# A change to a kernel

A Trainium2 kernel in raw Bass. Each change is traced through the code before it is run; then its result is given, and at the end why.

## The inputs

From the reference program:

~~~python
D_MODEL = 1024
BATCH = 1
SEQ = 512
DEPTH = 2
N_A_LAYERS = DEPTH // 2
N_B_LAYERS = DEPTH - N_A_LAYERS
CONV_KERNEL = 31
HEAD_DIM = 64
N_HEADS = D_MODEL // HEAD_DIM
DILATED_GROUPS = ((128, 1), (512, 4), (2048, 16))
N_DGROUPS = len(DILATED_GROUPS)
GROUP_WIDTH = N_HEADS * HEAD_DIM
BLOCK = 128
ROPE_THETA = 10000.0
N_EXPERT_GROUPS = 4
EXPERTS_PER_GROUP = 4
N_EXPERTS = N_EXPERT_GROUPS * EXPERTS_PER_GROUP
TOP_K_INNER = 2
D_EXPERT = D_MODEL // 2
EPS = 1e-6
kernel_name = "yoco_conformer_dilated_attn_hmoe"
_drawn_inputs = setup_inputs
def setup_inputs(seed: int = 0) -> dict:
    key = jax.random.key(seed)
    ks = jax.random.split(key, 24)
    f32 = jnp.float32
    D = D_MODEL
    def nrm(k, shape, fan_in):
        return jax.random.normal(k, shape, f32) * (fan_in ** -0.5)
    def gain(k, shape):
        return 1.0 + 0.05 * jax.random.normal(k, shape, f32)
    def bias(k, shape):
        return 0.02 * jax.random.normal(k, shape, f32)
    return {
        "x": jax.random.normal(ks[0], (BATCH, SEQ, D), f32),
        "a_norm": gain(ks[1], (N_A_LAYERS, D)),
        "a_w_in": nrm(ks[2], (N_A_LAYERS, D, 2 * D), D),
        "a_b_in": bias(ks[3], (N_A_LAYERS, 2 * D)),
        "a_w_dw": nrm(ks[4], (N_A_LAYERS, CONV_KERNEL, D), CONV_KERNEL),
        "a_b_dw": bias(ks[5], (N_A_LAYERS, D)),
        "a_ln_g": gain(ks[6], (N_A_LAYERS, D)),
        "a_ln_b": bias(ks[7], (N_A_LAYERS, D)),
        "a_w_out": nrm(ks[8], (N_A_LAYERS, D, D), D),
        "a_b_out": bias(ks[9], (N_A_LAYERS, D)),
        "kv_norm": gain(ks[10], (D,)),
        "w_kv": nrm(ks[11], (D, 2 * N_DGROUPS * GROUP_WIDTH), D),
        "b_norm": gain(ks[12], (N_B_LAYERS, D)),
        "b_w_q": nrm(ks[13], (N_B_LAYERS, D, N_DGROUPS * GROUP_WIDTH), D),
        "b_w_o": nrm(ks[14], (N_B_LAYERS, GROUP_WIDTH, D), GROUP_WIDTH),
        "ffn_norm": gain(ks[15], (DEPTH, D)),
        "router_group": nrm(ks[16], (DEPTH, D, N_EXPERT_GROUPS), D),
        "router_expert": nrm(ks[17], (DEPTH, N_EXPERT_GROUPS, D, EXPERTS_PER_GROUP), D),
        "w_gate": nrm(ks[18], (DEPTH, N_EXPERTS, D, D_EXPERT), D),
        "w_up": nrm(ks[19], (DEPTH, N_EXPERTS, D, D_EXPERT), D),
        "w_down": nrm(ks[20], (DEPTH, N_EXPERTS, D_EXPERT, D), D_EXPERT),
        "final_norm": gain(ks[21], (D,)),
    }
def setup_inputs(seed=0):
    import zlib
    import numpy as np
    out = dict(_drawn_inputs(seed))
    spreads = {}
    factors = {'kv_norm': 3.571, 'b_norm': 8.0}
    for name, (base, spread) in spreads.items():
        noise = np.random.default_rng([zlib.crc32(name.encode()), seed]).standard_normal(out[name].shape)
        drawn = base * np.exp(spread * noise) if base else spread * noise
        out[name] = __import__('jax').numpy.asarray(drawn.astype(out[name].dtype))
    for name, factor in factors.items():
        out[name] = (out[name] * factor).astype(out[name].dtype)
    return out
~~~

## The kernel

This version passes the check below. Parts that the changes do not touch are left out, as marked.

~~~python
from contextlib import ExitStack
import concourse.bass as bass
from concourse import mybir
ALU = mybir.AluOpType
ACT = mybir.ActivationFunctionType
AX = mybir.AxisListType.X
F32 = mybir.dt.float32
F32R = mybir.dt.float32r
BF16 = mybir.dt.bfloat16
U16 = mybir.dt.uint16
U32 = mybir.dt.uint32
I32 = mybir.dt.int32
P = 128
D = 1024
T = 512
NT = T // P
KT = D // P
CONV = 31
PAD = CONV - 1
HEAD = 64
NP_HEADS = D // HEAD // 2
NG = 3
E = 16
EG = 4
F = 512
FT = F // P
EPS = 1e-6
MAXC = T // P
XB = 8
SLOTS = E + XB
NOWHERE = 8 * T
BIG = 1e30
NU = 3
PH = 4
CB = P // PH
TP = T // PH
LAGS = (CONV + PH - 2) // PH + 1
BY_TAPS = (0, 2, 4)
BY_BANDS = (1, 3, 5, 6, 7)
KV_ORDER = ([(1, 0), (0, 0), (1, 1), (1, 2), (0, 1)] + [(1, kt) for kt in range(3, KT)]
            + [(0, kt) for kt in range(2, KT)])
V_NORM = {"a": 0, "f0": 8, "kv": 16, "q": 24, "f1": 32}
NORM_COLS = 40
PREV, OWN, PHASE, OWN_T, PREV_T, PHASE_T = range(6)
C_BIN, C_BDW, C_LNG, C_LNB, C_ONE, C_TAP, C_WDW = 0, 16, 48, 56, 64, 96, 192
CONV_COLS = C_WDW + len(BY_BANDS) * PH * LAGS * PH
class Steps:
    def __init__(self, eng, sem):
        self.eng, self.sem, self.n, self.base = eng, sem, 0, 0
    def mark(self, ins):
        ins.then_inc(self.sem, 1)
        self.n += 1
    def wait(self, back=0):
        self.eng.wait_ge(self.sem, self.base + self.n - back)
    def step(self, ins):
        self.mark(ins)
        self.wait()
    def enter(self, i, per):
        self.base = i * per + 0
        self.saved, self.per = self.n, per
    def leave(self, trips):
        assert self.n - self.saved == self.per, (self.n - self.saved, self.per)
        self.base = 0
        self.n = self.saved + self.per * trips
class Count:
    def __init__(self, sem, keys, per):
        self.sem = sem
        self.before = {k: sum(per[:i]) for i, k in enumerate(keys)}
    def at(self, key, n):
        return self.before[key] + n
def build_program(nc, a):
    x, out = a["x"], a["out"]
    xn_dram = [nc.dram_tensor(f"xn_dram{l}", (T, D), F32).ap() for l in range(2)]
    y_dram = [nc.dram_tensor(f"y_dram{l}", (2 * T, D), F32).ap() for l in range(2)]
    u_dram = nc.dram_tensor("u_dram", (KT, P, T), F32).ap()
    c_dram = nc.dram_tensor("c_dram", (KT, P, T), F32).ap()
    x_dram = nc.dram_tensor("x_dram", (T, D), F32).ap()
    with ExitStack() as ctx:
        def sb(name, shape, dt=F32):
            return ctx.enter_context(nc.sbuf_tensor(name, shape, dt))
        def sem(name):
            return ctx.enter_context(nc.semaphore(name))
        base = (nc.sbuf_base + 63) // 64 * 64
        def at(name, kib, shape, dt=F32):
            return nc.alloc_sbuf_tensor_at(name, shape, dt, offset=base + int(kib * 1024))
        X = at("X", 0, [P, NT, D])
        HT = at("HT", 16, [P, KT, T])
        HTQ = at("HTQ", 32, [P, KT, T])
        WR = at("WR", 48, [P, 6 * 4096])
        WO = at("WO", 144, [P, KT, D])
        SC = at("SC", 176, [P, 7680])
# ... lines 92 to 104 left out
        xgl = [at(f"xgl{b}", 168 + 4 * b, [P, KT, P], F32R) for b in range(2)]
        WOh, WOl = at("WOh", 112, [P, KT, D], F32R), at("WOl", 144, [P, KT, D], F32R)
        HTh, HTl = at("HTh", 16, [P, KT, T], F32R), at("HTl", 32, [P, KT, T], F32R)
        HQh, HQl = at("HQh", 48, [P, KT, T], F32R), at("HQl", 64, [P, KT, T], F32R)
# ... lines 109 to 111 left out
        KQ = at("KQ", 132, [P, 4, NG, T])
# ... lines 113 to 119 left out
        NM = at("NM", 202.5, [P, 16])
        vT = at("vT", 203.5, [P, T])
        PS = [ctx.enter_context(nc.psum_tensor(f"PS{b}", [P, 512], F32)) for b in range(8)]
# ... lines 123 to 126 left out
        def cut(buf, at, *dims):
            n = 1
            for d in dims:
                n *= d
            ap = buf[:, at:at + n]
            if len(dims) == 2:
                return ap.rearrange("p (a b) -> p a b", a=dims[0])
            if len(dims) == 3:
                return ap.rearrange("p (a b c) -> p a b c", a=dims[0], b=dims[1])
            if len(dims) == 4:
                return ap.rearrange("p (a b c d) -> p a b c d", a=dims[0], b=dims[1], c=dims[2])
            return ap
        XN = {"a": cut(HTQf, 0, NT, D), "f0": cut(HTQf, 0, NT, D), "f1": cut(HTQf, 0, NT, D),
# ... lines 140 to 143 left out
        SL = at("silu_t", 96, [P, KT, T])
# ... lines 145 to 150 left out
        W_U = LAGS - 1 + TP
# ... lines 152 to 180 left out
        def rs(*dims, dt=F32):
            nonlocal o
            n = 1
            for d in dims:
                n *= d
            ap = cut(HTQf, o, *dims)
            o += n
            return ap.bitcast(dt) if dt != F32 else ap
# ... lines 189 to 226 left out
        scol = [rs(1, dt=U32) for _ in range(2)]
        dcol = [rs(1, dt=U32) for _ in range(2)]
        ones48 = rs(MAXC - 1, E)
        limits = rs(MAXC + 1)
        xcols = rs(XB)
        tie_w = rs(EG)
        eidx = rs(E)
        assert o <= 4096
        o = 4096
        def ms(*dims, dt=F32):
            nonlocal o
            n = 1
            for d in dims:
                n *= d
            w = n * mybir.dt.size(dt) // 4
            ap = SC[:, o:o + w]
            o += w
            ap = ap.bitcast(dt) if dt != F32 else ap
            names = "abcd"[:len(dims)]
            return ap if len(dims) == 1 else ap.rearrange(f"p ({' '.join(names)}) -> p {' '.join(names)}", **dict(zip(names, dims)))
        seq_i, seq = ms(P, dt=I32), ms(P)
        part_i = ms(2 * NT, dt=I32)
        what = ms(2 * NT, 4)
        rk_hot = ms(2 * NT, P, dt=BF16)
        col_hot = ms(2 * NT, SLOTS)
        col_what = ms(2 * NT, 4, SLOTS, dt=BF16)
        found = ms(4, SLOTS)
        assert o <= 5632
        Kh = [KQ[:, h, :, :] for h in range(2)]
        Qh = [KQ[:, 2 + h, :, :] for h in range(2)]
        Pm = [Pm2[:, h * 1920:(h + 1) * 1920] for h in range(2)]
        masks_b = masks[:, :, :].bitcast(BF16)
        fin_g = cut(WR, 5 * 4096, D)
        x_in = [sem(f"x_in{n}") for n in range(NT)]
        const_in, cvec_in, bout_in, wout_in = sem("const_in"), sem("cvec_in"), sem("bout_in"), sem("wout_in")
        norms = ("a", "f0", "kv", "f1", "out")
        half = KT // 2
        sq_done = Count(sem("sq_done"), norms, [NT] * 5)
        eps_set = sem("eps_set")
        std_ready = Count(sem("std_ready"), norms, [NT] * 5)
        xn_ready = Count(sem("xn_ready"), norms, [NT] * 4 + [0])
        xT_ready = Count(sem("xT_ready"), norms, [KT] * 4 + [0])
        ht_act = Count(sem("ht_act"), norms, [KT, half, 2 * KT, half, 0])
        ht_dve = Count(sem("ht_dve"), norms, [KT, half, 2 * KT, half, 0])
        x_upd = Count(sem("x_upd"), norms, [0] + [NT] * 4)
        v_steps, p_steps = sem("v_steps"), sem("p_steps")
        win_in = [sem(f"win_in{b}") for b in range(2)]
        u_mm, sig_done, glu_done, conv_mm, yph_done = (sem(s) for s in ("u_mm", "sig_done", "glu_done", "conv_mm", "yph_done"))
        lead_done = Count(sem("lead_done"), ("w_in", "w_out"), [KT, KT])
        wil_done, taps_done = sem("wil_done"), sem("taps_done")
        ug_out, yph_out = sem("ug_out"), sem("yph_out")
        uph_in = [sem(f"uph_in{b}") for b in range(2)]
        conv_in = [sem(f"conv_in{b}") for b in range(2)]
        bout_added, mean_mm, ln_d, ln_sq, var_mm = (sem(s) for s in ("bout_added", "mean_mm", "ln_d", "ln_sq", "var_mm"))
        ln_n, silu_done, wout_mm = (sem(s) for s in ("ln_n", "silu_done", "wout_mm"))
        silu_lead, silu_trail = sem("silu_lead"), sem("silu_trail")
        conv_init = sem("conv_init")
        L2 = range(2)
        xn_stored = Count(sem("xn_stored"), L2, [NT * 16] * 2)
        rt_in = Count(sem("rt_in"), L2, [16] * 2)
        iota_done = Count(sem("iota_done"), L2, [4] * 2)
        src_ready = Count(sem("src_ready"), L2, [1] * 2)
        logit_mm = Count(sem("logit_mm"), L2, [1] * 2)
        gdiff = Count(sem("gdiff"), L2, [1] * 2)
        gexp_done = Count(sem("gexp_done"), L2, [2] * 2)
        both_ready = Count(sem("both_ready"), L2, [1] * 2)
        rank_mm = Count(sem("rank_mm"), L2, [1] * 2)
        routed = Count(sem("routed"), L2, [1] * 2)
        hot_ready = Count(sem("hot_ready"), L2, [1] * 2)
# ... lines 296 to 310 left out
        hidT_done = [sem(f"hidT_done{l}") for l in L2]
        y_done = [sem(f"y_done{l}") for l in L2]
        gh_done, gl_done, uh_done, ul_done, xh_done, xl_done, y_free = (
            [sem(f"{name}{l}") for l in L2] for name in ("gh_done", "gl_done", "uh_done", "ul_done", "xh_done", "xl_done", "y_free"))
        y_stored = [[sem(f"y_stored{l}{b}") for b in range(2)] for l in L2]
        y_back = [sem(f"y_back{n}") for n in range(NT)]
        att_const, masks_in = sem("att_const"), sem("masks_in")
        wu_raw = [sem(f"wu_raw{s}") for s in range(NU)]
        wh_done, wl_done, unit_mm, att_init = (sem(s) for s in ("wh_done", "wl_done", "unit_mm", "att_init"))
        pairs_done, row_done = sem("pairs_done"), sem("row_done")
        rope_ab_done, hi_done, oTh_done, oTl_done, x_spilled = (sem(s) for s in ("rope_ab_done", "hi_done", "oTh_done", "oTl_done", "x_spilled"))
        rope_done, v_done = (sem(s) for s in ("rope_done", "v_done"))
        s1_mm, max_done, row_mm, vT_done, v_mm = (sem(s) for s in ("s1_mm", "max_done", "row_mm", "vT_done", "v_mm"))
        s2_mm, exp_done, pv_mm, oT_done, wo_mm = (sem(s) for s in ("s2_mm", "exp_done", "pv_mm", "oT_done", "wo_mm"))
        fin_in, y_ready, out_stored = sem("fin_in"), sem("y_ready"), sem("out_stored")
        def in_phases(ap):
            return ap.rearrange("p (t s) -> p s t", s=PH)
        def turned(ap):
            return ap.rearrange("p (s t) -> p s t", s=PH)
        block = ctx.enter_context(nc.Block())
        @block.sync
        def _(sp):
            for n in range(NT):
                sp.dma_start(X[:, n, :], x[0, n * P:(n + 1) * P, :]).then_inc(x_in[n], 16)
            for b in range(2):
                sp.dma_start(w_in_sb[b].rearrange("p a b c -> p (a b c)"), a["w_in"][b]).then_inc(win_in[b], 16)
            def expert_load(l, j, b, dst, name, s):
                src = a[name][bass.ds(j, 1), :, :].rearrange("e p n -> (e p) n") if not isinstance(j, int) else a[name][j]
                sp.dma_start(dst[b].rearrange("p a b -> p (a b)"), src).then_inc(s[l][b], 16)
            for c in range(2, KT):
                sp.wait_ge(wil_done, c - 1)
                sp.dma_start(w_in_sb[c % 2].rearrange("p a b c -> p (a b c)"), a["w_in"][c]).then_inc(win_in[c % 2], 16)
            sp.wait_ge(u_mm, KT)
            sp.wait_ge(taps_done, len(BY_TAPS))
            sp.dma_start(WO[:, :, :], a["w_out"]).then_inc(wout_in, 16)
            sp.wait_ge(conv_in[0], (len(BY_BANDS) + 1) // 2 * PH * 16)
            expert_load(0, 0, 0, wg, "w_gate", wg_in)
            expert_load(0, 0, 0, wu, "w_up", wu_in)
            expert_load(0, 1, 1, wg, "w_gate", wg_in)
            sp.wait_ge(silu_trail, KT)
            expert_load(0, 1, 1, wu, "w_up", wu_in)
            def moe_sp(l):
                for n in range(NT):
                    sp.wait_ge(xn_ready.sem, xn_ready.at(f"f{l}", n + 1))
                    sp.dma_start(xn_dram[l][n * P:(n + 1) * P, :], XN[f"f{l}"][:, n, :]).then_inc(xn_stored.sem, 16)
                if l == 0:
                    sp.wait_ge(wout_mm, 2 * NT)
                    for b in range(2):
                        expert_load(0, b, b, wd, "w_down", wd_in)
                if l == 1:
                    for b in range(2):
                        expert_load(1, E + b, b, wg, "w_gate", wg_in)
                        expert_load(1, E + b, b, wu, "w_up", wu_in)
                    expert_load(1, E + 1, 1, wd, "w_down", wd_in)
                    expert_load(1, E, 0, wd, "w_down", wd_in)
                sp.wait_ge(routed.sem, routed.at(l, 1))
                last = sp.value_load(last_i[0:1, 0:1], min_val=E // 2 - 1, max_val=(E + XB) // 2 - 1)
                two = sp.value_load(two_i[0:1, 0:1], min_val=0, max_val=1)
                seconds = sp.value_load(two_i[0:1, 1:2], min_val=E // 2 * 16, max_val=(E + XB) // 2 * 16)
                before = sp.value_load(last_i[0:1, 1:2], min_val=E // 2 - 2, max_val=(E + XB) // 2 - 2)
                def expert_loads(i, bs, uses):
                    for b in bs:
                        j = sp.value_load(blk_e[0:1, bass.ds(2 * i + b, 1)], min_val=0, max_val=E - 1) + l * E
                        for dst, name, s, used in ((wg, "w_gate", wg_in, gate_mm), (wu, "w_up", wu_in, up_mm), (wd, "w_down", wd_in, down_mm)):
                            sp.wait_ge(used[l], uses + b)
                            expert_load(l, j, b, dst, name, s)
                with sp.Fori(1, last) as i:
                    expert_loads(i, (0, 1), 2 * i - 1)
                expert_loads(last, (0,), 2 * before + 1)
                with sp.If(two > 0):
                    expert_loads(last, (1,), 2 * before + 1)
# ... lines 382 to 387 left out
            def unit(src, s):
                sp.dma_start(wraw[:, s, :], src).then_inc(wu_raw[s], 16)
# ... lines 390 to 417 left out
        def _(pool):
# ... lines 419 to 424 left out
            for b in range(2):
                nc.gpsimd.memset(uph[b][:, :, 0:LAGS - 1], 0.0).then_inc(conv_init, 1)
            pool.wait_ge(bout_in, 16)
            pool.wait_ge(xn_ready.sem, xn_ready.at("a", NT))
            pool.wait_ge(ht_dve.sem, ht_dve.at("a", KT))
# ... lines 430 to 439 left out
                def gather(b, n):
                    nc.gpsimd.tensor_copy(scol[b], src_ids[:, bass.ds(2 * n + b, 1)]).then_inc(scol_done[l], 1)
                    if not isinstance(n, int) or n > 0:
                        pool.wait_ge(xgT_mm[l][b], n)
                    pool.wait_ge(scol_done[l], 2 * n + b + 1)
                    nc.gpsimd.tensor_tensor(idle[:, :], ident[:, 0:1], ident[:, 0:1], ALU.mult)
                    pool.indirect_dma_start(xg[b], None, xn_dram[l], bass.IndirectOffsetOnAxis(ap=scol[b], axis=0),
                                            bounds_check=T - 1, oob_is_err=False).then_inc(gathered[l][b], 16)
                def scatter(b, n):
                    nc.gpsimd.tensor_copy(dcol[b], slot_ids[:, bass.ds(2 * n + b, 1)]).then_inc(dcol_done[l], 1)
                    pool.wait_ge(y_done[l], 2 * n + (b + 2))
                    pool.wait_ge(dcol_done[l], 2 * n + (b + 1))
                    nc.gpsimd.tensor_tensor(idle[:, :], ident[:, 0:1], ident[:, 0:1], ALU.mult)
                    pool.indirect_dma_start(y_dram[l], bass.IndirectOffsetOnAxis(ap=dcol[b], axis=0), yst[b], None,
                                            bounds_check=2 * T - 1, oob_is_err=False).then_inc(y_stored[l][b], 16)
# ... lines 455 to 461 left out
                def stored(n):
                    for b in range(2):
                        pool.wait_ge(y_stored[l][b], n * 16)
                    nc.gpsimd.tensor_tensor(spare[:, 7:8], ident[:, 0:1], ident[:, 0:1], ALU.mult).then_inc(y_free[l], 1)
                def pair(i, more):
                    if not isinstance(i, int):
                        stored(i)
                    for b in range(2):
                        if more:
                            pool.wait_ge(gathered[l][b], (i + 2) * 16)
                            gather(b, i + 2)
                        scatter(b, i)
# ... lines 474 to 511 left out
        def _(act):
            act.dma_start(ident[:, :], a["ident"]).then_inc(const_in, 16)
            act.dma_start(vn[:, :], a["norm_vecs"]).then_inc(const_in, 16)
            act.dma_start(c16[:, :], a["c16"]).then_inc(const_in, 16)
            act.dma_start(cv, a["conv_vecs"]).then_inc(cvec_in, 16)
            act.dma_start(b_out_sb, a["b_out"].to_broadcast([P, D])).then_inc(bout_in, 16)
            act.dma_start(rt.rearrange("p a b -> p (a b)"), a["router"][0]).then_inc(rt_in.sem, 16)
            def norm_act(k):
                def square(n):
                    if k == "a":
                        act.wait_ge(x_in[n], 16)
                    else:
                        act.wait_ge(x_upd.sem, x_upd.at(k, n + 1))
                    nc.scalar.activation(XN[k][:, n, :], X[:, n, :], ACT.Square, accum_out=ss[:, n:n + 1]).then_inc(sq_done.sem, 1)
# ... lines 526 to 534 left out
                if k == "kv":
                    for s in range(2):
                        leading(s, 16, s, None)
                    for m, (q, kt) in enumerate(KV_ORDER):
# ... lines 539 to 543 left out
                        dst, v = (HQh, V_NORM["q"]) if q else (HTh, V_NORM["kv"])
                        nc.scalar.activation(dst[:, kt, :], PS[kt][:, :], ACT.Copy, scale=vn[:, v + kt:v + kt + 1]).then_inc(ht_act.sem, 1)
                    return
                if k == "a":
                    leading_in(0)
                    for kt in range(KT):
                        act.wait_ge(xT_ready.sem, xT_ready.at(k, kt + 1))
                        nc.scalar.activation(turned(HTh[:, kt, :]), in_phases(PS[kt][:, :]), ACT.Copy,
                                             scale=vn[:, V_NORM[k] + kt:V_NORM[k] + kt + 1]).then_inc(ht_act.sem, 1)
                    return
                for kt in range(KT):
                    if kt % 2 == 0:
                        act.wait_ge(xT_ready.sem, xT_ready.at(k, kt + 1))
                        nc.scalar.activation(HT[:, kt, :], PS[kt][:, :], ACT.Copy, scale=vn[:, V_NORM[k] + kt:V_NORM[k] + kt + 1]).then_inc(ht_act.sem, 1)
            def leading_in(c):
                act.wait_ge(win_in[c % 2], (c // 2 + 1) * 16)
                if c >= 2:
                    act.wait_ge(u_mm, c - 1)
                nc.scalar.activation(wih[c % 2][:, :, :, :], w_in_sb[c % 2], ACT.Copy).then_inc(lead_done.sem, 1)
            act.wait_ge(const_in, 48)
            for c, s in enumerate(y_done):
                nc.scalar.activation(spare[:, 4 + c:5 + c], ident[:, 0:1], ACT.Copy).then_inc(s, 1)
            norm_act("a")
            act.wait_ge(cvec_in, 16)
            def sigmoid(c):
                act.wait_ge(u_mm, c + 1)
                if c >= 2:
                    act.wait_ge(glu_done, c - 1)
                nc.scalar.activation(sig[c % 2], PS[2 * (c % 2) + 1][:, :], ACT.Sigmoid,
                                     bias=cv[:, C_BIN + KT + c:C_BIN + KT + c + 1]).then_inc(sig_done, 1)
            def into_phases(c):
                n = BY_BANDS.index(c)
                act.wait_ge(glu_done, c + 1)
                act.dma_start(u_dram[c], ug[n % 2]).then_inc(ug_out, 16)
                act.wait_ge(ug_out, 16 * (n + 1))
                act.wait_ge(conv_init, 4)
                if n >= 2:
                    act.wait_ge(conv_mm, n - 1)
                there = u_dram[c].rearrange("(q c) (s t) -> s c q t", q=PH, s=PH)
                for s in range(PH):
                    act.dma_start(uph[n % 2][s * CB:(s + 1) * CB, :, LAGS - 1:], there[s]).then_inc(uph_in[n % 2], 16)
            def out_of_phases(c):
                n = BY_BANDS.index(c)
                act.wait_ge(yph_done, n + 1)
                act.dma_start(c_dram[c], yph[n % 2]).then_inc(yph_out, 16)
                act.wait_ge(yph_out, 16 * (n + 1))
                back = c_dram[c].rearrange("(r c) (q t) -> q c r t", r=PH, q=PH)
                for q in range(PH):
                    act.dma_start(HTQ[q * CB:(q + 1) * CB, c, :].rearrange("p (r t) -> p r t", r=PH), back[q]).then_inc(conv_in[n % 2], 16)
            leading_in(1)
            sigmoid(0)
            leading_in(2)
            sigmoid(1)
            into_phases(1)
            leading_in(3)
            sigmoid(2)
            leading_in(4)
            sigmoid(3)
            into_phases(3)
            leading_in(5)
            out_of_phases(1)
            sigmoid(4)
            leading_in(6)
            sigmoid(5)
            into_phases(5)
            leading_in(7)
            out_of_phases(3)
            sigmoid(6)
            into_phases(6)
            out_of_phases(5)
            sigmoid(7)
            into_phases(7)
            out_of_phases(6)
            out_of_phases(7)
            act.wait_ge(wout_in, 16)
            act.wait_ge(bout_added, NT)
            for c in range(KT):
                nc.scalar.activation(WOh[:, c, :], WO[:, c, :], ACT.Copy).then_inc(lead_done.sem, 1)
            for c in range(KT):
                act.wait_ge(ln_d, c + 1)
                if c >= 2:
                    act.wait_ge(var_mm, c - 1)
                nc.scalar.activation(lnsq[c % 2], HTQ[:, c, :], ACT.Square).then_inc(ln_sq, 1)
            act.wait_ge(ln_d, KT + 1)
            nc.scalar.activation(lnstd, lnstd, ACT.Sqrt).then_inc(ln_sq, 1)
            for c in range(KT):
                act.wait_ge(ln_n, c + 1)
                nc.scalar.activation(SL[:, c, :].rearrange("p (t s) -> p s t", s=PH), HTQ[:, c, :].rearrange("p (s t) -> p s t", s=PH),
                                     ACT.Silu, bias=cv[:, C_LNB + c:C_LNB + c + 1],
                                     scale=cv[:, C_LNG + c:C_LNG + c + 1]).then_inc(silu_done, 1)
                act.wait_ge(silu_done, c + 1)
                nc.scalar.activation(HTh[:, c, :], SL[:, c, :], ACT.Copy).then_inc(silu_lead, 1)
            def moe_act(l):
                norm_act(f"f{l}")
                act.wait_ge(gdiff.sem, gdiff.at(l, 1))
                nc.scalar.activation(gexp, gexp, ACT.Exp).then_inc(gexp_done.sem, 1)
                nc.scalar.activation(pick, pick, ACT.Exp).then_inc(gexp_done.sem, 1)
                def lead(src, dst, w_in, done, n):
                    act.wait_ge(w_in, n * 16)
                    for q in range(2):
                        kts = slice(q * KT // 2, (q + 1) * KT // 2)
                        nc.scalar.activation(dst[:, kts, :], src[:, kts, :], ACT.Copy).then_inc(done, 1)
                def gate_lead(b, n, used):
                    if used is not None:
                        act.wait_ge(gate_mm[l], used)
                    lead(wg[b], wgh, wg_in[l][b], gh_done[l], n)
                def up_lead(b, n, used):
                    if used is not None:
                        act.wait_ge(up_mm[l], used)
                    lead(wu[b], wuh, wu_in[l][b], uh_done[l], n)
                def rows_lead(b, n):
                    act.wait_ge(xgT_done[l][b], n)
                    nc.scalar.activation(xgh[b][:, :, :], xgT[b], ACT.Copy).then_inc(xh_done[l], 1)
                gate_lead(0, 1, None)
                up_lead(0, 1, None)
                for b in range(2):
                    rows_lead(b, 1)
                act.wait_ge(routed.sem, routed.at(l, 1))
                two = act.value_load(two_i[0:1, 0:1], min_val=0, max_val=1)
                last = act.value_load(last_i[0:1, 0:1], min_val=E // 2 - 1, max_val=(E + XB) // 2 - 1)
                def pair(i, more):
                    def silu_gate(b):
                        act.wait_ge(gate_mm[l], 2 * i + (b + 1))
                        act.wait_ge(hid_done[l], 2 * i + (b + 1))
                        nc.scalar.activation(sil, PS[0][:, :], ACT.Silu).then_inc(sil_done[l], 1)
                    def store_y(b):
                        act.wait_ge(down_mm[l], 2 * i + (b + 1))
                        act.wait_ge(y_free[l], i + 1)
                        nc.scalar.activation(yst[b][:, 0:512], PS[3][:, :], ACT.Copy)
                        nc.scalar.activation(yst[b][:, 512:1024], PS[4][:, :], ACT.Copy).then_inc(y_done[l], 1)
                    silu_gate(0)
                    if more:
# ... lines 676 to 696 left out
            def leading(s, n, m, used):
                act.wait_ge(wu_raw[s], n)
                if used is not None:
                    act.wait_ge(unit_mm, used)
                nc.scalar.activation(wh[:, s, :], wraw[:, s, :], ACT.Copy).then_inc(wh_done, 1)
            norm_act("kv")
            with act.Fori(0, NP_HEADS) as i:
                def copy_leading(h):
# ... lines 705 to 708 left out
                    else:
                        act.wait_ge(rope_done, 12 * i + 12)
                        act.wait_ge(s1_mm, 8 * i + 4)
                    nc.scalar.activation(QKh[0:HEAD, 0, :, :], Qh[h][0:HEAD, :, :], ACT.Copy)
                    if h == 0:
                        act.wait_ge(rope_done, 12 * i + 10)
                        nc.scalar.activation(QKh[0:HEAD, 1, 0:2, :], Kh[h][0:HEAD, 0:2, :], ACT.Copy)
                        act.wait_ge(rope_done, 12 * i + 11)
                        nc.scalar.activation(QKh[0:HEAD, 1, 2, :], Kh[h][0:HEAD, 2, :], ACT.Copy).then_inc(hi_done, 1)
                    else:
                        nc.scalar.activation(QKh[0:HEAD, 1, :, :], Kh[h][0:HEAD, :, :], ACT.Copy).then_inc(hi_done, 1)
                for u in range(9):
                    g = u - 6
                    if g >= 0:
                        act.wait_ge(unit_mm, 9 * i + (u + 1))
                        if g > 0:
                            act.wait_ge(v_mm, 3 * i + g)
                        nc.scalar.activation(vT[:, :], PS[2 + g % 2][:, :], ACT.Copy).then_inc(vT_done, 1)
                    leading(u % NU, 48 * i + 16 * (u // NU + 2), u, 9 * i + (u + 1))
                    if u == 5:
# ... lines 729 to 731 left out
                    if g >= 0:
                        act.wait_ge(v_mm, 3 * i + (g + 1))
                        nc.scalar.activation(Vs[:, g, :, :, 0:HEAD], PS[2 + g % 2][:, :].rearrange("p (n h d) -> p n h d", n=NT, h=2),
                                             ACT.Copy).then_inc(v_done, 1)
                for h in range(2):
                    for k in range(4):
# ... lines 738 to 741 left out
            for c in range(KT):
                nc.scalar.activation(HQh[:, c, :], oT[:, c, :], ACT.Copy).then_inc(oTh_done, 1)
            for m in range(9 * NP_HEADS + NU, 9 * NP_HEADS + KT):
                leading(m % NU, 16 * (m // NU + 1), m, m - NU + 1)
# ... lines 746 to 748 left out
        def _(dve):
            steps = Steps(dve, v_steps)
            V = nc.vector
# ... lines 752 to 792 left out
            def trailing_in(c):
                dve.wait_ge(lead_done.sem, lead_done.at("w_in", c + 1))
                V.tensor_tensor(wil[c % 2][:, :, :, :], w_in_sb[c % 2], wih[c % 2][:, :, :, :].bitcast(F32), ALU.subtract).then_inc(wil_done, 1)
            dve.wait_ge(const_in, 48)
            norm_dve("a")
            dve.wait_ge(cvec_in, 16)
            def spread(c):
                i, n = BY_BANDS.index(c), PH * LAGS * PH
                if i >= 2:
                    dve.wait_ge(conv_mm, i - 1)
                V.tensor_tensor(band[i % 2][:, :, :, :].rearrange("p q m (r c) -> p (q m r) c", r=PH),
                                cv[:, C_ONE:C_ONE + CB].rearrange("p (o c) -> p o c", o=1).to_broadcast([P, n, CB]),
                                cv[:, C_WDW + i * n:C_WDW + (i + 1) * n].rearrange("p (n o) -> p n o", o=1).to_broadcast([P, n, CB]),
                                ALU.mult)
            def gated(c):
                dve.wait_ge(sig_done, c + 1)
                if c in BY_TAPS:
                    dst, gate, u = in_phases(upad[:, PAD:]), turned(sig[c % 2]), turned(PS[2 * (c % 2)][:, :])
                else:
                    n = BY_BANDS.index(c)
                    if n >= 2:
                        dve.wait_ge(ug_out, 16 * (n - 1))
                    dst, gate, u = ug[n % 2], sig[c % 2], PS[2 * (c % 2)][:, :]
                V.scalar_tensor_tensor(dst, u, cv[:, C_BIN + c:C_BIN + c + 1], gate, ALU.add, ALU.mult).then_inc(glu_done, 1)
            def taps(c, first, last):
                w = C_TAP + BY_TAPS.index(c) * (CONV + 1)
                for t in range(first, last):
                    tap, win = cv[:, w + t:w + t + 1], upad[:, t:t + T]
                    if t == 0:
                        dve.wait_ge(glu_done, c + 1)
                        steps.mark(V.tensor_scalar(accv[0], win, tap, cv[:, w + CONV:w + CONV + 1], ALU.mult, ALU.add))
                    elif t == 1:
                        steps.mark(V.tensor_scalar(accv[1], win, tap, None, ALU.mult))
                    else:
                        steps.wait(1)
                        steps.mark(V.scalar_tensor_tensor(accv[t % 2], win, tap, accv[t % 2], ALU.mult, ALU.add))
            def tapped(c):
                steps.wait()
                V.tensor_tensor(turned(HTQ[:, c, :]), in_phases(accv[0]), in_phases(accv[1]), ALU.add).then_inc(taps_done, 1)
                dve.wait_ge(taps_done, BY_TAPS.index(c) + 1)
            def biased(c):
                n = BY_BANDS.index(c)
                dve.wait_ge(conv_mm, n + 1)
                if n >= 2:
                    dve.wait_ge(yph_out, 16 * (n - 1))
                V.tensor_tensor(yph[n % 2].rearrange("p (q t) -> p q t", q=PH), PS[6 + n % 2][:, :].rearrange("p (q t) -> p q t", q=PH),
                                cv[:, C_BDW + c * PH:C_BDW + (c + 1) * PH].rearrange("p (q o) -> p q o", o=1).to_broadcast([P, PH, TP]),
                                ALU.add).then_inc(yph_done, 1)
# ... lines 841 to 852 left out
            trailing_in(4)
            taps(2, 0, 12)
            gated(3)
            biased(1)
            trailing_in(5)
            spread(5)
            taps(2, 12, CONV)
            tapped(2)
            gated(4)
            biased(3)
            trailing_in(6)
            taps(4, 0, 6)
            gated(5)
            spread(6)
            trailing_in(7)
            taps(4, 6, 10)
            gated(6)
            taps(4, 10, 20)
            biased(5)
            spread(7)
            taps(4, 20, 25)
            gated(7)
            taps(4, 25, CONV)
            tapped(4)
            biased(6)
            biased(7)
            dve.wait_ge(mean_mm, 1)
            for b in range(2):
                dve.wait_ge(conv_in[b], (len(BY_BANDS) + 1 - b) // 2 * PH * 16)
            for c in range(KT):
                V.tensor_tensor(HTQ[:, c, :], HTQ[:, c, :], PS[4][:, :], ALU.subtract).then_inc(ln_d, 1)
            def wo_trail(c):
                dve.wait_ge(lead_done.sem, lead_done.at("w_out", c + 1))
                steps.mark(V.tensor_tensor(WOl[:, c, :], WO[:, c, :], WOh[:, c, :].bitcast(F32), ALU.subtract))
            for c in range(5):
                wo_trail(c)
            dve.wait_ge(var_mm, KT)
            V.tensor_scalar(lnstd, PS[5][:, :], EPS, None, ALU.add).then_inc(ln_d, 1)
            dve.wait_ge(ln_sq, KT + 1)
            steps.step(V.reciprocal(lnstd, lnstd))
            dve.wait_ge(ln_d, KT)
            for c in range(KT + 2):
                if c < KT:
                    V.tensor_tensor(HTQ[:, c, :], HTQ[:, c, :], lnstd, ALU.mult).then_inc(ln_n, 1)
                if c >= 2:
                    if c - 2 >= 5:
                        wo_trail(c - 2)
                    dve.wait_ge(silu_lead, c - 1)
                    V.tensor_tensor(HTl[:, c - 2, :], SL[:, c - 2, :], HTh[:, c - 2, :].bitcast(F32), ALU.subtract).then_inc(silu_trail, 1)
            def projected(n, mm, k):
                for h in range(2):
                    dve.wait_ge(mm, 2 * n + h + 1)
                    ins = V.tensor_tensor(X[:, n, h * 512:(h + 1) * 512], X[:, n, h * 512:(h + 1) * 512], PS[2 * n + h][:, :], ALU.add)
                    steps.mark(ins) if h == 0 else ins.then_inc(x_upd.sem, 1)
                steps.wait()
                dve.wait_ge(x_upd.sem, x_upd.at(k, n + 1))
            def combined(n, l):
                dve.wait_ge(y_back[n], 32 * (l + 1))
                steps.step(V.scalar_tensor_tensor(X[:, n, :], yg[0][:, n, :], wt[0][:, n, :], X[:, n, :], ALU.mult, ALU.add))
                V.scalar_tensor_tensor(X[:, n, :], yg[1][:, n, :], wt[1][:, n, :], X[:, n, :], ALU.mult, ALU.add).then_inc(x_upd.sem, 1)
                dve.wait_ge(x_upd.sem, x_upd.at(("kv", "out")[l], n + 1))
            dve.wait_ge(bout_added, NT)
            norm_dve("f0", lambda n: projected(n, wout_mm, "f0"))
            def bc(ap, *shape):
                return ap.to_broadcast(list(shape))
            def first_max(values, top1, onehot, scratch):
                steps.step(V.tensor_reduce(top1, values, AX, ALU.max))
                steps.step(V.tensor_tensor(onehot, values, bc(top1, P, NT, EG), ALU.is_equal))
                steps.step(V.tensor_tensor(onehot, onehot, tie_w.rearrange("p (a b) -> p a b", a=1).to_broadcast([P, NT, EG]), ALU.mult))
                steps.step(V.tensor_reduce(scratch, onehot, AX, ALU.max))
                steps.step(V.tensor_tensor(onehot, onehot, bc(scratch, P, NT, EG), ALU.is_equal))
            def routing(l):
                dve.wait_ge(xn_stored.sem, xn_stored.at(l, NT * 16))
                dve.wait_ge(xT_ready.sem, xT_ready.at(f"f{l}", KT))
                for g in range(EG):
                    steps.mark(V.memset(tie_w[:, g:g + 1], float(EG - g)))
                for e in range(E):
                    steps.mark(V.memset(eidx[:, e:e + 1], float(e)))
                    steps.mark(V.memset(pos[:, 0, e:e + 1], float(e)))
                for c in range(MAXC + 1):
# ... lines 933 to 969 left out
                def spread(ap, pat, *shape, **kw):
                    return ap.rearrange(pat, **kw).to_broadcast(list(shape))
# ... lines 972 to 1028 left out
            def moe_dve(l):
# ... lines 1030 to 1032 left out
                gain = vn[:, V_NORM[f"f{l}"]:V_NORM[f"f{l}"] + KT]
                def trail(raw, hi, lo, lead_done, done, m):
                    for q in range(2):
                        kts = slice(q * KT // 2, (q + 1) * KT // 2)
                        dve.wait_ge(lead_done, 2 * m + (q + 1))
                        V.tensor_tensor(lo[:, kts, :], raw[:, kts, :], hi[:, kts, :].bitcast(F32), ALU.subtract).then_inc(done, 1)
                def gate_trail(b, m):
                    trail(wg[b], wgh, wgl[b], gh_done[l], gl_done[l], m)
                def up_trail(b, m):
                    trail(wu[b], wuh, wul[b], uh_done[l], ul_done[l], m)
                def copy_xgT(b, n):
                    dve.wait_ge(xgT_mm[l][b], n)
                    for q in range(2):
                        ins = V.tensor_tensor(xgT[b][:, 4 * q:4 * q + 4, :], PS[5 + q][:, :].rearrange("p (a b) -> p a b", a=4),
                                              gain[:, 4 * q:4 * q + 4].rearrange("p (a o) -> p a o", o=1).to_broadcast([P, 4, P]), ALU.mult)
                    ins.then_inc(xgT_done[l][b], 1)
                def rows_trail(b, m):
                    dve.wait_ge(xh_done[l], m + 1)
                    V.tensor_tensor(xgl[b][:, :, :], xgT[b], xgh[b][:, :, :].bitcast(F32), ALU.subtract).then_inc(xl_done[l], 1)
# ... lines 1052 to 1058 left out
                    def hidden(b):
                        dve.wait_ge(sil_done[l], 2 * i + (b + 1))
                        dve.wait_ge(up_mm[l], 2 * i + (b + 1))
                        V.tensor_tensor(hid, PS[1][:, :], sil, ALU.mult).then_inc(hid_done[l], 1)
                    def copy_hidT(b):
                        dve.wait_ge(hT_mm[l], 2 * i + (b + 1))
                        if b == 1:
                            dve.wait_ge(down_mm[l], 2 * i + 1)
                        V.tensor_copy(hidT.rearrange("p a b -> p (a b)"), PS[2][:, :]).then_inc(hidT_done[l], 1)
# ... lines 1068 to 1095 left out
            def trailing(s, m):
                dve.wait_ge(wh_done, m)
                V.tensor_tensor(wl[:, s, :], wraw[:, s, :], wh[:, s, :].bitcast(F32), ALU.subtract).then_inc(wl_done, 1)
# ... lines 1099 to 1101 left out
            with dve.Fori(0, NP_HEADS) as i:
# ... lines 1103 to 1118 left out
                def maxima(h):
                    dve.wait_ge(s1_mm, 8 * i + (4 * h + 1))
                    steps.mark(V.tensor_reduce(NM[:, 1:3], PS[4][:, :].rearrange("p (a b) -> p a b", a=2), AX, ALU.max, negate=True))
                    dve.wait_ge(s1_mm, 8 * i + (4 * h + 2))
                    steps.mark(V.tensor_reduce(NM[:, 0:1], PS[5][:, 0:P], AX, ALU.max, negate=True))
                    steps.mark(V.tensor_reduce(NM[:, 3:4], PS[5][:, P:3 * P], AX, ALU.max, negate=True))
                    for k in (2, 3):
                        dve.wait_ge(s1_mm, 8 * i + (4 * h + k + 1))
                        steps.mark(V.tensor_reduce(NM[:, 4 * k - 4:4 * k], PS[4 + k][:, :].rearrange("p (a b) -> p a b", a=4), AX, ALU.max, negate=True))
                    steps.wait()
                    V.tensor_tensor(NM[:, 4:8], NM[:, 4:8], NM[:, 8:12], ALU.min).then_inc(max_done, 1)
                def maxima_row(h):
                    dve.wait_ge(row_mm, 2 * i + (h + 1))
                    steps.step(V.tensor_copy(rowt[0:1, :], PS[0][0:1, :]))
                    one = "p (o t n) -> p o n t"
                    V.tensor_tensor(Qh[h][HEAD:HEAD + 1, 0, :], PS[1][0:1, :], rowt[0:1, :], ALU.min)
                    V.tensor_tensor(Qh[h][HEAD:HEAD + 1, 1:, :].rearrange("p g (n t) -> p g n t", n=NT),
                                    PS[1][0:1, :].rearrange(one, o=1, n=NT).to_broadcast([1, NG - 1, NT, P]),
                                    rowt[0:1, :].rearrange(one, o=1, n=NT).to_broadcast([1, NG - 1, NT, P]), ALU.min).then_inc(row_done, 1)
# ... lines 1138 to 1143 left out
                for h in range(2):
                    O = PS[3 - h]
# ... lines 1146 to 1163 left out
        def _(pe):
            M = nc.tensor
            def norm_pe(k):
                if k in ("f0", "f1"):
                    pe.wait_ge(x_upd.sem, x_upd.at(k, NT))
                for n in range(NT):
                    pe.wait_ge(xn_ready.sem, xn_ready.at(k, n + 1))
                    for kt in range(KT):
                        ins = M.transpose(PS[kt][:, n * P:(n + 1) * P], XN[k][:, n, kt::KT], ident[:, :])
                        if n == NT - 1:
                            ins.then_inc(xT_ready.sem, 1)
            def normed(k):
                n = {"a": KT}.get(k, KT // 2)
                pe.wait_ge(ht_act.sem, ht_act.at(k, n))
                pe.wait_ge(ht_dve.sem, ht_dve.at(k, n))
            pe.wait_ge(const_in, 48)
            norm_pe("a")
            def project_in(c):
# ... lines 1182 to 1209 left out
            def convolve(c):
                n = BY_BANDS.index(c)
                pe.wait_ge(uph_in[n % 2], (n // 2 + 1) * PH * 16)
                pe.wait_ge(glu_done, c + 1)
                if n >= 2:
                    pe.wait_ge(yph_done, n - 1)
                for q in range(PH):
                    for m in range(LAGS):
                        ins = M.matmul(PS[6 + n % 2][:, q * TP:(q + 1) * TP], band[n % 2][:, q, m, :], uph[n % 2][:, q, LAGS - 1 - m:LAGS - 1 - m + TP],
                                       start=m == 0, stop=m == LAGS - 1)
                ins.then_inc(conv_mm, 1)
# ... lines 1221 to 1247 left out
            for c in range(KT):
                pe.wait_ge(silu_trail, c + 1)
                for n in range(NT):
                    hi, lo = HTh[:, c, n * P:(n + 1) * P], HTl[:, c, n * P:(n + 1) * P]
                    for h in range(2):
                        dst, cols = PS[2 * n + h][:, :], slice(h * 512, (h + 1) * 512)
                        M.matmul(dst, hi, WOh[:, c, cols], start=c == 0, stop=False)
                        M.matmul(dst, hi, WOl[:, c, cols], start=False, stop=False)
                        ins = M.matmul(dst, lo, WOh[:, c, cols], start=False, stop=c == KT - 1)
                        if c == KT - 1:
                            ins.then_inc(wout_mm, 1)
# ... lines 1259 to 1281 left out
                def transpose_rows(b, n):
                    pe.wait_ge(gathered[l][b], n * 16)
                    if b == 1 or not isinstance(n, int):
                        pe.wait_ge(xgT_done[l][1 - b], n - 1 if b == 0 else n)
                    for kt in range(KT):
                        ins = M.transpose(PS[5 + kt // 4][:, (kt % 4) * P:(kt % 4 + 1) * P], xg[b][:, kt::KT], ident[:, :])
                    ins.then_inc(xgT_mm[l][b], 1)
                for b in range(2):
                    transpose_rows(b, 1)
                def project(dst, b, m, hi, lo, ready):
                    pe.wait_ge(xl_done[l], m + 1)
                    for kt in range(KT):
                        if kt % (KT // 2) == 0:
                            pe.wait_ge(ready, 2 * m + (kt // (KT // 2) + 1))
                        M.matmul(dst, xgh[b][:, kt, :], hi[:, kt, :], start=kt == 0, stop=False)
                        M.matmul(dst, xgh[b][:, kt, :], lo[:, kt, :], start=False, stop=False)
                        ins = M.matmul(dst, xgl[b][:, kt, :], hi[:, kt, :], start=False, stop=kt == KT - 1)
                    return ins
                def pair(i, more):
                    def gate(b):
                        if b == 1:
                            pe.wait_ge(sil_done[l], 2 * i + 1)
                        project(PS[0][:, :], b, 2 * i + b, wgh, wgl[b], gl_done[l]).then_inc(gate_mm[l], 1)
                    def up(b):
                        project(PS[1][:, :], b, 2 * i + b, wuh, wul[b], ul_done[l]).then_inc(up_mm[l], 1)
                    def transpose_hidden(b):
                        pe.wait_ge(hid_done[l], 2 * i + (b + 2))
                        for ft in range(FT):
                            ins = M.transpose(PS[2][:, ft * P:(ft + 1) * P], hid[:, ft::FT], ident[:, :])
                        ins.then_inc(hT_mm[l], 1)
                    def down(b):
                        pe.wait_ge(wd_in[l][b], (i + 1) * 16)
                        pe.wait_ge(hidT_done[l], 2 * i + (b + 1))
                        pe.wait_ge(y_done[l], 2 * i + (b + 1))
                        for h in range(2):
                            for ft in range(FT):
                                ins = M.matmul(PS[3 + h][:, :], hidT[:, ft, :], wd[b][:, ft, h * 512:(h + 1) * 512],
                                               start=ft == 0, stop=ft == FT - 1)
                        ins.then_inc(down_mm[l], 1)
# ... lines 1321 to 1346 left out
            def prepared(q, kt):
                pe.wait_ge(ht_dve.sem, ht_dve.at("kv", KV_ORDER.index((q, kt)) + 1))
            with pe.Fori(0, NP_HEADS) as i:
                def packed(n):
                    return slice(n * P, (n + 1) * P)
                def tile_of(g, n):
                    return slice(n * P, (n + 1) * P) if g == 0 else slice(n, T, NT)
# ... lines 1354 to 1386 left out
                def turn(g):
                    pe.wait_ge(vT_done, 3 * i + (g + 1))
                    for n in range(NT):
                        ins = M.transpose(PS[2 + g % 2][:, n * P:(n + 1) * P], vT[:, tile_of(g, n)], ident[:, :])
                    ins.then_inc(v_mm, 1)
                def lay_mask(bank, blocks):
                    if len(set(blocks)) == 1:
                        M.matmul(PS[bank][:, :], ident_b, masks_b[:, blocks[0]:blocks[0] + 1, :].to_broadcast([P, 4, P]), start=True, stop=False)
                    else:
                        for j, m in enumerate(blocks):
                            M.matmul(PS[bank][:, j * P:(j + 1) * P], ident_b, masks_b[:, m, :], start=j == 0, stop=False)
# ... lines 1398 to 1417 left out
                def max_rows(h):
                    pe.wait_ge(max_done, 2 * i + (h + 1))
                    if h == 1:
                        pe.wait_ge(row_done, 2 * i + 2)
                    for n in range(NT):
                        M.transpose(PS[0][0:1, n * P:(n + 1) * P], NM[:, n:n + 1], ident[:, :])
                    for n in range(NT):
                        ins = M.transpose(PS[1][0:1, n::NT], NM[:, NT + n:NT + n + 1], ident[:, :])
                    ins.then_inc(row_mm, 1)
# ... lines 1427 to 1444 left out
                def weigh(h):
                    pe.wait_ge(v_done, 3 * i + 3)
                    O = PS[3 - h]
# ... lines 1448 to 1490 left out
def bf16_bits(x):
    import numpy as np
    return (np.ascontiguousarray(x, np.float32).view(np.uint32) >> 16).astype(np.uint16)
def constants():
# ... lines 1495 to 1506 left out
    cos = np.tile(np.cos(ang), (4, 1)).astype(np.float32)
    sin = np.tile(np.sin(ang), (4, 1)).astype(np.float32)
# ... lines 1509 to 1512 left out
def lay_out(i):
# ... lines 1514 to 1526 left out
    by_block = np.tile(f["a_b_dw"][0].reshape(KT * PH, CB).T, (PH, 1))
    same = np.tile(np.eye(CB, dtype=np.float32), (PH, 1))
# ... lines 1529 to 1533 left out
    a["w_in"] = asc(f["a_w_in"][0].reshape(P, KT, 2, KT, P).transpose(3, 0, 1, 2, 4).reshape(KT, P, KT * 2 * P))
    a["w_out"] = f["a_w_out"][0].reshape(KT, P, D)
    a["b_out"] = f["a_b_out"][0].reshape(1, D)
    kv = f["w_kv"].reshape(P, KT, 2, NG, NP_HEADS, P)
# ... lines 1538 to 1546 left out
def kernel(**inputs):
    import concourse.bacc as bacc
    from concourse.bass_utils import run_bass_kernel_spmd
    nc = bacc.Bacc("TRN2", target_bir_lowering=False, num_devices=1)
    arrays = {**lay_out(inputs), **constants()}
    aps = {n: nc.dram_tensor(n, v.shape, mybir.dt.from_np(v.dtype), kind="ExternalInput").ap() for n, v in arrays.items()}
    aps["w_out"] = aps["w_out"].rearrange("c p n -> p c n")
    aps["out"] = nc.dram_tensor("out", (1, T, D), F32, kind="ExternalOutput").ap()
    build_program(nc, aps)
    r = run_bass_kernel_spmd(nc, [arrays], core_ids=[0])
    return r.results[0]["out"]
~~~

## The check

Each version is built for the chip and then run in the instruction-level simulator with its race detector on. The run must end, and the outputs must be finite and agree with the reference within bounds. A version can fail by a data race, a semaphore race, a deadlock, NaN or inf, wrong values, a read of memory that it has not written, or a refusal by the build. The simulator fills memory that was never written with NaN and refuses most reads of bytes that still belong to an earlier tile.

## Change 1, to the kernel above

~~~diff
--- before.py
+++ after.py
@@ -342,8 +342,9 @@
                 sp.dma_start(w_in_sb[c % 2].rearrange("p a b c -> p (a b c)"), a["w_in"][c]).then_inc(win_in[c % 2], 16)
             sp.wait_ge(u_mm, KT)
             sp.wait_ge(taps_done, len(BY_TAPS))
-            sp.dma_start(WO[:, :, :], a["w_out"]).then_inc(wout_in, 16)
+            sp.dma_start(WO[:, 0:KT // 2, :], a["w_out"][:, 0:KT // 2, :]).then_inc(wout_in, 16)
             sp.wait_ge(conv_in[0], (len(BY_BANDS) + 1) // 2 * PH * 16)
+            sp.dma_start(WO[:, KT // 2:, :], a["w_out"][:, KT // 2:, :]).then_inc(wout_in, 16)
             expert_load(0, 0, 0, wg, "w_gate", wg_in)
             expert_load(0, 0, 0, wu, "w_up", wu_in)
             expert_load(0, 1, 1, wg, "w_gate", wg_in)
@@ -615,17 +616,24 @@
             into_phases(7)
             out_of_phases(6)
             out_of_phases(7)
-            act.wait_ge(wout_in, 16)
+            def wo_lead(c):
+                if c % (KT // 2) == 0:
+                    act.wait_ge(wout_in, 16 * (2 * c // KT + 1))
+                nc.scalar.activation(WOh[:, c, :], WO[:, c, :], ACT.Copy).then_inc(lead_done.sem, 1)
             act.wait_ge(bout_added, NT)
-            for c in range(KT):
-                nc.scalar.activation(WOh[:, c, :], WO[:, c, :], ACT.Copy).then_inc(lead_done.sem, 1)
+            for c in range(KT // 2):
+                wo_lead(c)
             for c in range(KT):
                 act.wait_ge(ln_d, c + 1)
                 if c >= 2:
                     act.wait_ge(var_mm, c - 1)
                 nc.scalar.activation(lnsq[c % 2], HTQ[:, c, :], ACT.Square).then_inc(ln_sq, 1)
+            wo_lead(4)
+            wo_lead(5)
             act.wait_ge(ln_d, KT + 1)
             nc.scalar.activation(lnstd, lnstd, ACT.Sqrt).then_inc(ln_sq, 1)
+            wo_lead(6)
+            wo_lead(7)
             for c in range(KT):
                 act.wait_ge(ln_n, c + 1)
                 nc.scalar.activation(SL[:, c, :].rearrange("p (t s) -> p s t", s=PH), HTQ[:, c, :].rearrange("p (s t) -> p s t", s=PH),
@@ -884,7 +892,7 @@
             def wo_trail(c):
                 dve.wait_ge(lead_done.sem, lead_done.at("w_out", c + 1))
                 steps.mark(V.tensor_tensor(WOl[:, c, :], WO[:, c, :], WOh[:, c, :].bitcast(F32), ALU.subtract))
-            for c in range(5):
+            for c in range(KT // 2):
                 wo_trail(c)
             dve.wait_ge(var_mm, KT)
             V.tensor_scalar(lnstd, PS[5][:, :], EPS, None, ALU.add).then_inc(ln_d, 1)
@@ -895,7 +903,7 @@
                 if c < KT:
                     V.tensor_tensor(HTQ[:, c, :], HTQ[:, c, :], lnstd, ALU.mult).then_inc(ln_n, 1)
                 if c >= 2:
-                    if c - 2 >= 5:
+                    if c - 2 >= KT // 2:
                         wo_trail(c - 2)
                     dve.wait_ge(silu_lead, c - 1)
                     V.tensor_tensor(HTl[:, c - 2, :], SL[:, c - 2, :], HTh[:, c - 2, :].bitcast(F32), ALU.subtract).then_inc(silu_trail, 1)
~~~

### Trace

1. The hunks, in order.
   - SP: the single `WO` load becomes two, `WO[:, 0:KT // 2, :]` (chunks 0..3) and `WO[:, KT // 2:, :]` (chunks 4..7). The second moves below the `conv_in[0]` wait. Both increment `wout_in` by 16.
   - ACT: `wo_lead(c)` replaces the wait and loop. It waits `wout_in` at c = 0 and c = 4, copies `WO` to `WOh`, and increments `lead_done`. Chunks 0..3 come before the squares, 4 and 5 after them, 6 and 7 after the Sqrt.
   - DVE: the early `wo_trail` loop goes from 5 trips to 4, touching `WOl`, `v_steps` and `lead_done`.
   - DVE: the later `wo_trail` condition goes from `>= 5` to `>= KT // 2`.

2. Bytes of the split load. `WO` starts at 144 KiB with 8 chunks of 1024 fp32, so 4 KiB a chunk. The first DMA fills 144..160 KiB and the second 160..176 KiB. The source `a["w_out"]` has been rearranged `"c p n -> p c n"`, so slicing its middle dim gives [128, 4, 1024], the same shape as the destination. Dim 0 is still the partitions. Both halves together cover chunks 0..7 once, so no element stays unwritten.

3. Values of the ACT wait. `16 * (2 * c // KT + 1)`: c = 0 gives 16 * (0 + 1) = 16; c = 4 gives 16 * (8 // 8 + 1) = 32. Other c skip the wait because c % 4 is nonzero. The totals match two DMAs of 16 each, so both waits are reachable.

4. What does the wait for 16 mean? The lines are `sp.dma_start(WO[:, 0:KT // 2, :], ...).then_inc(wout_in, 16)`, then `sp.wait_ge(conv_in[0], ...)`, then `sp.dma_start(WO[:, KT // 2:, :], ...).then_inc(wout_in, 16)`. The conv wait is (5 + 1) // 2 * 4 * 16 = 192. Those 192 come from `out_of_phases` of n = 0, 2, 4, that is c = 1, 5, 7, four DMAs of 16 each, all issued by ACT. No SP line waits on `wout_in`.
   Is the second DMA possibly in flight while ACT still waits for 16? ACT issues `out_of_phases(7)` before reaching `wo_lead(0)`, and then waits only for `wout_in` and `bout_added`. So SP can pass the conv wait and issue the second load without ACT having consumed the 16. Nothing stops both loads from being outstanding together.

5. Could the conv wait imply that the first load has landed? The `conv_in[0]` increments come from ACT-queue copies of `c_dram` into `HTQ`. They follow `yph_out`, `yph_done` and `conv_mm`, and none of the printed lines in that chain waits on `wout_in`. The first load starts after `u_mm` and `taps_done`; its completion is in no chain that reaches SP's second `dma_start`. Could queue order on SP serve instead? The Trainium skill's page "DMA: Bandwidth & Descriptors" says that completion is not FIFO per issuing engine, that each participating engine posts its own +1, and that two DMAs in flight on one semaphore let the wait for the first pass on increments of the second. That is the present form: 16 may be made of, say, 10 from the first load and 6 from the second. The page asks for one semaphore per in-flight slot. The suspicion stands: the wait at 16 can be met by different increments.

6. Consequence for data. If the count is met by a mixture, `nc.scalar.activation(WOh[:, 0, :], WO[:, 0, :], ...)` reads `WO` chunk 0 while its DMA has not wholly landed. On an ordinary schedule the first load has a long lead over the last band copies, so the values would likely be right; the ordering is still absent.

7. Comparison of other shared DMA counts in the printed code. `const_in` takes three loads and is waited at 48, the total; `conv_in[b]` at its totals; `ug_out` is waited by ACT after every store; `win_in[b]` gets its next load only after `wil_done`; `uph_in[n % 2]` is refilled only after `conv_mm`. None of these waits for a prefix while a later increment that is ordered neither after the wait nor after the earlier increments may be in flight. `wout_in` at 16 is different in kind.

8. Does the wait at 32 have the same fault? It equals the sum of both loads, so every increment is needed. It closes: chunks 4..7 are complete before `wo_lead(4)`.

9. Deadlock check. ACT's `wo_lead(4)` needs the second load, which needs conv copies ACT issued earlier; SP does not wait on anything later of ACT's. The squares need `var_mm` c - 1 and `ln_d` c + 1; DVE produces all eight `ln_d` before `wo_trail(0)`. DVE then needs `lead_done` 9..12, given by `wo_lead(0..3)` ahead of the squares. Old trip c = 4 would have needed `lead_done` 13, which now comes after the squares, but the loop ends at 3. DVE waits `var_mm` 8, raises `ln_d` to 9, ACT does Sqrt (`ln_sq` 9), DVE proceeds. No cycle appears.

10. Later DVE trips. At c = 6, `wo_trail(4)` waits `lead_done` 8 + 5 = 13, at c = 9 `wo_trail(7)` waits 16. ACT issues leads 4..7 before the first Silu, and Silu only needs `ln_n`, which DVE has raised. Marks total 4 + 4 = 8, as 5 + 3 before, so `steps` ends at the same value.

11. Does `WOl` overwrite `WO` before `WOh` has read it? `WOl` sits at 144 as `WO` does, and `wo_trail(c)` waits for the lead of c. It subtracts in place, on the same elements. Chunks 4..7 of the second load (160..176 KiB) are not touched by `wo_trail(0..3)`, which stay in 144..160.

12. PE use. `M.matmul(dst, hi, WOl[:, c, cols], ...)` follows `silu_trail` c + 1, raised by a DVE instruction issued after `wo_trail(c)`; for chunk 4 that pairing is new but is the one chunks 5..7 use. `WOh` is ordered through `silu_lead` and `lead_done`. `WOh` second half (128..144 KiB) is now written after the squares; SL covers 96..112. The addresses of `lnsq` and `lnstd` are left out, yet the earlier version kept `WOh` live from before the squares, so these could not overlap it.

13. Weighing. Counts, shapes, liveness and progress hold. The fault is `wout_in` at 16 with a second 16 unordered against it, present in the dependency structure on every schedule. A race detector that follows semaphores should name that wait first; the associated unordered read of `WO` ranks second, and wrong values are improbable. The forecast is a semaphore race on `wout_in`.

Verdict before the run: it fails with a semaphore race (chance of passing: 8 in 100).

### Result

The version failed with a semaphore race.

~~~text
SemaphoreRace: SP (I-127) increments semaphore 107:wout_in from 16 to 32 and is not ordered after Activation (I-1424)'s wait for it >= 16, which can be met by SP (I-125) (incremented it to 16) and also by this update: on hardware the wait may pass after either.
~~~

## Trying a fix

Steps 4 and 5 found this fault: I-125 is SP's first `WO` load, I-127 its second, and I-1424 ACT's wait for `wout_in` >= 16. The repair must order the second load's increment after the first's; an SP wait does so without another semaphore.

~~~diff
--- before.py
+++ after.py
@@ -345,4 +345,5 @@
             sp.dma_start(WO[:, 0:KT // 2, :], a["w_out"][:, 0:KT // 2, :]).then_inc(wout_in, 16)
             sp.wait_ge(conv_in[0], (len(BY_BANDS) + 1) // 2 * PH * 16)
+            sp.wait_ge(wout_in, 16)
             sp.dma_start(WO[:, KT // 2:, :], a["w_out"][:, KT // 2:, :]).then_inc(wout_in, 16)
             expert_load(0, 0, 0, wg, "w_gate", wg_in)
~~~

When SP issues the second load, all 16 increments of the first have arrived, so only they can meet ACT's wait at 16. The wait at 32 still counts both loads. The new SP wait depends only on a DMA already issued, so it closes no cycle, and no count changes. The remaining risk is a second fault around the moved `WOh` copies and left-out overlays, which the trace's liveness steps make unlikely. Chance of passing: 92 in 100.

The patched version passed the check.

The run confirms that the SP wait removes the race, and the check found no second fault; the patched version was not run on a chip. The patch cures the fault but adds more order than the data needs: the two loads fill disjoint halves of `WO` and can no longer overlap. The cause's "must order the second load's increment after the first's" is too strong, since a semaphore for each load would also serve.

## Why change 1 failed

The deciding rule comes from the message, a wait that either update can meet, and from the Trainium skill's DMA page: up to 16 engines each post their own +1, and two in-flight DMAs on one semaphore can fill a count early. A later increment is safe when it is ordered after the wait or after the increments that the wait counted. The passing kernel had one load and a wait at its total.

The values on a chip could be wrong: `wo_lead(0)` could read `WO` chunk 0 before it has fully landed. The page records such stale reads on trn2; this kernel was not run there.

The trace in hindsight. Steps 4 and 5 hold and decided it. The result settles step 13's doubt whether the semaphore wait would be named before the unordered read of `WO`. That read, the consequence in step 6, is gone in the patched version, since the second load is issued only after the first has landed. Step 6's "long lead" is a guess; the message agrees for this run, in which the first load made the 16. The absence of deadlock in steps 9 and 10 rests partly on left-out PE lines, and the patched version's pass bears it out. Step 12's `lnsq` and `lnstd` addresses are left out.

To carry over. When one DMA is split into several on a single semaphore, check whether any wait takes less than the sum, and whether a later load can be issued before that wait has passed and before the earlier load has landed; if so, give each load its own semaphore, make the issuer wait for the earlier load first, or order the later load after the wait that takes less than the sum.
